# Hybrid transformer layer: gated recurrence, two attentions, convolutional FFN, embedding gate

A Trainium2 kernel in Tile, and a series of changes to it. Each change is traced through the code, then its result is given.

`run_groups` walks the list `flat` of k-groups; each k-group loads weight chunks through `raw`, splits them into `wh` and `wl`, and issues matmuls for four `b` steps into `gpsum` banks. In the last k-group of a `Group`, the `evac` of each `b` runs one `b` step later through `later`. Every `b` step ends with one `tick`, which advances each generator in `bg` once: transposes, statistics, the recurrence `hgrn`, `prep` and `attention`. Most activations are [128, 512] tiles of the one tag `pg` in `pages`, and `mbank` hands out the four `mpsum` banks. Dependencies between engines follow from the order in which the code accesses the tiles, so a read must stand after its write in that order, and a slot returns after the last access to its tile.

## The inputs

The reference program's inputs, by name, type and shape:

~~~text
x: float32 [1, 512, 2048]
p: float32 [1, 1, 512, 256]
attn_norm: float32 [1, 2048]
w_in: float32 [1, 2048, 6662]
fox_bf: float32 [1, 6]
lb_logits: float32 [1, 512]
hgrn_onorm: float32 [1, 128]
fox_qnorm: float32 [1, 128]
fox_knorm: float32 [1, 128]
moba_qnorm: float32 [1, 128]
moba_knorm: float32 [1, 128]
w_out: float32 [1, 2048, 2048]
ffn_norm: float32 [1, 2048]
w_gate: float32 [1, 2048, 5632]
w_up: float32 [1, 2048, 5632]
conv_w: float32 [1, 3, 5632]
conv_b: float32 [1, 5632]
w_down: float32 [1, 5632, 2048]
ple_norm: float32 [1, 2048]
w_ple_gate: float32 [1, 2048, 2048]
w_ple_proj: float32 [1, 256, 2048]
~~~

## The kernel

This version passes the check below.

~~~python
import math
from contextlib import ExitStack
import concourse.bass as bass
import concourse.tile as tile
from concourse import mybir
from concourse._compat import with_exitstack
from concourse.masks import make_identity
F32 = mybir.dt.float32
F32R = mybir.dt.float32r
I32 = mybir.dt.int32
AF = mybir.ActivationFunctionType
ALU = mybir.AluOpType
AX = mybir.AxisListType
P = 128
T = 512
NT = T // P
D = 2048
KT = D // P
NB = 512
A_H, B_H, C_H = 4, 6, 6
D_FF = 5632
NJ = D_FF // NB
PLE = 256
EPS = 1e-6
TINY = 1e-30
NEG = -1e30
QSCALE = 128 ** -0.5
AQ, AFC, AI, AG = 0, 512, 1024, 1536
BQ, BK, BV, BF_ = 2048, 2816, 3584, 4352
CQ, CK, CV = 4358, 5126, 5894
CHUNK = 1056
class Group:
    def __init__(self, form, w, rows, cols, act, kts, evac, need=None, kpg=4, kpc=2):
        self.form, self.w, self.rows, self.cols, self.act = form, w, rows, cols, act
        self.n = sum(n for _, n in cols)
        self.evac = evac
        self.need = need
        self.kgs = [kts[i : i + kpg] for i in range(0, len(kts), kpg)]
        self.kpc = kpc
        self.ps = None
@with_exitstack
def hybrid_layer_kernel(
    ctx: ExitStack,
    tc: tile.TileContext,
    x, p, attn_norm, w_in, fox_bf, lb_logits, hgrn_onorm, fox_qnorm, fox_knorm,
    moba_qnorm, moba_knorm, w_out, ffn_norm, w_gate, w_up, conv_w, conv_b, w_down,
    ple_norm, w_ple_gate, w_ple_proj, out, dbg=None,
):
    nc = tc.nc
    PE, ACT, DVE, POOL, SP = nc.tensor, nc.scalar, nc.vector, nc.gpsimd, nc.sync
    x, p, out = x[0], p[0, 0], out[0]
    w_in, w_out, w_gate, w_up = w_in[0], w_out[0], w_gate[0], w_up[0]
    w_down, w_ple_gate, w_ple_proj = w_down[0], w_ple_gate[0], w_ple_proj[0]
    wpool = ctx.enter_context(tc.tile_pool(name="wpool", bufs=4))
    pages = ctx.enter_context(tc.tile_pool(name="pages", bufs=67))
    cpool = ctx.enter_context(tc.tile_pool(name="cpool", bufs=1))
    spool = ctx.enter_context(tc.tile_pool(name="spool", bufs=40))
    bpool = ctx.enter_context(tc.tile_pool(name="bpool", bufs=2))
    dpool = ctx.enter_context(tc.tile_pool(name="dpool", bufs=1, space=bass.MemoryType.DRAM))
    gpsum = ctx.enter_context(tc.tile_pool(name="gpsum", bufs=4, space=bass.MemoryType.PSUM))
    mpsum = ctx.enter_context(tc.tile_pool(name="mpsum", bufs=4, space=bass.MemoryType.PSUM))
    ctx.enter_context(tc.manual_schedule())
    uid = [0]
    def name(s):
        uid[0] += 1
        return f"{s}_{uid[0]}"
    def page(s="pg", dt=F32):
        return pages.tile([P, NB], dt, tag="pg", name=name(s))
    def small(s="sm"):
        return spool.tile([P, 16], F32, tag="sm", name=name(s))
    def const(shape, s, dt=F32):
        return cpool.tile(shape, dt, tag=s, name=s)
    def mbank():
        return mpsum.tile([P, NB], F32, tag="m", name=name("m"))
    def tap(key, ap):
        if dbg is not None and key in dbg:
            SP.dma_start(dbg[key], ap)
    ident = const([P, P], "ident")
    make_identity(nc, ident)
    ones = const([P, P], "ones")
    POOL.memset(ones, 1.0)
    neghalf = const([P, 16], "neghalf")
    POOL.memset(neghalf, -0.5)
    def rsqrt(y, a, n):
        t = small("nt")
        POOL.tensor_tensor(y[:, :n], a[:, :n], neghalf[:, :n], op=ALU.pow)
        POOL.tensor_tensor(t[:, :n], y[:, :n], y[:, :n], op=ALU.mult)
        POOL.tensor_tensor(t[:, :n], t[:, :n], a[:, :n], op=ALU.mult)
        POOL.tensor_scalar(t[:, :n], t[:, :n], -0.5, 1.5, op0=ALU.mult, op1=ALU.add)
        POOL.tensor_tensor(y[:, :n], y[:, :n], t[:, :n], op=ALU.mult)
    groups = []
    bg = []
    later = []
    def tick():
        for g in list(bg):
            try:
                next(g)
            except StopIteration:
                bg.remove(g)
    def drain(*gens):
        for g in gens:
            while g in bg:
                try:
                    next(g)
                except StopIteration:
                    bg.remove(g)
    chunks = []
    wstate = {"dma": 0, "split": 0}
    class Chunk:
        pass
    def chunk_dma(c):
        g = c.g
        c.raw = wpool.tile([P, CHUNK], F32, tag="raw", name=name("raw"), bufs=3)
        v = c.raw[:, : c.nk * g.n].rearrange("p (k n) -> p k n", k=c.nk)
        o = 0
        r0 = g.rows(c.kts[0])
        for c0, n in g.cols:
            SP.dma_start(
                v[:, :, o : o + n],
                g.w[r0 : r0 + c.nk * P, c0 : c0 + n].rearrange("(k p) n -> p k n", p=P),
            )
            o += n
    def chunk_split(c):
        m = c.nk * c.g.n
        c.h = wpool.tile([P, CHUNK], F32R, tag="wh", name=name("wh"), bufs=4)
        c.l = wpool.tile([P, CHUNK], F32R, tag="wl", name=name("wl"), bufs=4)
        ACT.copy(c.h[:, :m], c.raw[:, :m])
        DVE.tensor_tensor(c.l[:, :m], c.raw[:, :m], c.h[:, :m].bitcast(F32), op=ALU.subtract)
        c.raw = None
    def advance_dma(upto):
        while wstate["dma"] < min(upto, len(chunks)):
            chunk_dma(chunks[wstate["dma"]])
            wstate["dma"] += 1
    def advance_split(upto):
        while wstate["split"] < min(upto, len(chunks)):
            advance_dma(wstate["split"] + 1)
            chunk_split(chunks[wstate["split"]])
            wstate["split"] += 1
            advance_dma(wstate["split"] + 3)
    def run_groups(on_start=None):
        flat = []
        for g in groups:
            for i, kts in enumerate(g.kgs):
                cs = []
                for a in range(0, len(kts), g.kpc):
                    c = Chunk()
                    c.g, c.kts, c.nk = g, kts[a : a + g.kpc], len(kts[a : a + g.kpc])
                    c.i = len(chunks)
                    chunks.append(c)
                    cs.append(c)
                flat.append((g, i, kts, cs))
        on_start()
        for n, (g, i, kts, cs) in enumerate(flat):
            last = i == len(g.kgs) - 1
            if g.need:
                g.need(kts)
            advance_split(cs[-1].i + 1)
            nxt = flat[n + 1][3] if n + 1 < len(flat) else []
            if i == 0:
                g.ps = [None] * 4
            for b in range(4):
                if b * len(nxt) % 4 == 0 and b * len(nxt) // 4 < len(nxt):
                    advance_split(nxt[b * len(nxt) // 4].i + 1)
                if i == 0:
                    g.ps[b] = gpsum.tile([P, NB], F32, tag="g", name=name("g"))
                ps = g.ps[b]
                for c in cs:
                    vh = c.h[:, : c.nk * g.n].rearrange("p (k n) -> p k n", k=c.nk)
                    vl = c.l[:, : c.nk * g.n].rearrange("p (k n) -> p k n", k=c.nk)
                    for k, kt in enumerate(c.kts):
                        ah, al = g.act(kt)
                        st = i == 0 and kt == kts[0]
                        sp = last and kt == kts[-1]
                        if g.form == 1:
                            wh, wl = vh[:, k, b * P : b * P + P], vl[:, k, b * P : b * P + P]
                            PE.matmul(ps, wh, ah, start=st, stop=False)
                            PE.matmul(ps, wh, al, start=False, stop=False)
                            PE.matmul(ps, wl, ah, start=False, stop=sp)
                        else:
                            o = ps[:, : g.n]
                            th, tl = ah[:, b * P : b * P + P], al[:, b * P : b * P + P]
                            PE.matmul(o, th, vh[:, k, :], start=st, stop=False)
                            PE.matmul(o, th, vl[:, k, :], start=False, stop=False)
                            PE.matmul(o, tl, vh[:, k, :], start=False, stop=sp)
                while later:
                    later.pop(0)()
                if last:
                    later.append(lambda g=g, b=b, ps=ps: g.evac(b, ps))
                tick()
            if last:
                g.ps = None
        while later:
            later.pop(0)()
        while bg:
            tick()
    def rows_to_columns(parts, s):
        n = sum(r for _, r in parts)
        raw = page(s)
        POOL.memset(raw[:, :P], 0.0)
        o = 0
        for ap, r in parts:
            ACT.dma_start(raw[o : o + r, :P], ap)
            o += r
        ps = mbank()
        PE.transpose(ps[:, :P], raw[:, :P], ident)
        t = const([P, n], s)
        DVE.tensor_copy(t, ps[:, :n])
        return t
    def rows(ap, r):
        return ap.rearrange("o (r c) -> (o r) c", c=P) if r > 1 else ap
    xp = [[None] * 4 for _ in range(4)]
    def load_x(c):
        for t in range(NT):
            xp[t][c] = page("x")
            SP.dma_start(xp[t][c], x[t * P : t * P + P, c * NB : c * NB + NB])
    load_x(0)
    gains = rows_to_columns(
        [
            (rows(attn_norm, KT), KT), (rows(ffn_norm, KT), KT), (rows(ple_norm, KT), KT),
            (rows(lb_logits, A_H), A_H), (hgrn_onorm, 1), (fox_qnorm, 1), (fox_knorm, 1),
            (moba_qnorm, 1), (moba_knorm, 1),
        ],
        "gains",
    )
    g_attn, g_ffn, g_ple = gains[:, 0:KT], gains[:, KT : 2 * KT], gains[:, 2 * KT : 3 * KT]
    lbl = gains[:, 48:52]
    g_on, g_fq, g_fk, g_mq, g_mk = (gains[:, 52 + i : 53 + i] for i in range(5))
    state = {}
    class Act:
        def __init__(self, gain):
            self.gain = gain
            self.h, self.l = [None] * KT, [None] * KT
            self.ss = const([P, 4, 4], name("ss"))
            self.rstd = const([P, 4], name("rstd"))
            self.rb = None
            self.done = 0
            self.stats = 0
        def get(self, kt):
            return self.h[kt], self.l[kt]
        def turn(self, kt, src):
            c, o = kt // 4, (kt % 4) * P
            ps = mbank()
            for t in range(NT):
                PE.transpose(ps[:, t * P : t * P + P], src[t][c][:, o : o + P], ident)
            self.h[kt], self.l[kt] = page("ah", F32R), page("al", F32R)
            gk = self.gain[:, kt : kt + 1]
            ACT.activation(self.h[kt], ps, AF.Copy, scale=gk)
            DVE.scalar_tensor_tensor(
                self.l[kt], ps, gk, self.h[kt].bitcast(F32), op0=ALU.mult, op1=ALU.subtract
            )
            self.done += 1
        def stat(self, t, c, src):
            junk = page("junk")
            ACT.activation(junk, src[t][c], AF.Square, accum_out=self.ss[:, t, c : c + 1])
        def finish(self):
            a = small("a")
            DVE.tensor_reduce(a[:, :4], self.ss, axis=AX.X, op=ALU.add)
            POOL.tensor_scalar(a[:, :4], a[:, :4], 1.0 / D, EPS, op0=ALU.mult, op1=ALU.add)
            rsqrt(self.rstd, a, 4)
            self.stats = 1
        def broadcast(self):
            dg = page("dg")
            for t in range(NT):
                DVE.tensor_scalar(dg[:, t * P : t * P + P], ident, self.rstd[:, t : t + 1], None, op0=ALU.mult)
            ps = mbank()
            for t in range(NT):
                PE.matmul(ps[:, t * P : t * P + P], ones, dg[:, t * P : t * P + P], start=True, stop=True)
            self.rb = page("rb")
            DVE.tensor_copy(self.rb, ps)
        def stat_gen(self, src, c):
            for t in range(NT):
                self.stat(t, c, src)
                yield
        def turn_gen(self, src, c):
            for k in range(4):
                self.turn(4 * c + k, src)
                yield
        def finish_gen(self, rb):
            self.finish()
            yield
            if rb:
                self.broadcast()
                yield
    aT, cT, eT = Act(g_attn), Act(g_ffn), Act(g_ple)
    def need_turned(act):
        def need(kts):
            while act.done <= kts[-1]:
                assert bg
                tick()
        return need
    lb, oml = const([P, A_H], "lb"), const([P, A_H], "oml")
    def lower_bounds():
        m, e, s = small("lbm"), small("lbe"), small("lbs")
        n = A_H
        DVE.tensor_copy(m[:, :n], lbl)
        DVE.tensor_tensor(e[:, :n], lbl, m[:, :n], op=ALU.subtract)
        ACT.activation(e[:, :n], e[:, :n], AF.Exp)
        DVE.reciprocal(s[:, :n], e[:, :n])
        DVE.tensor_tensor(e[:, :n], e[:, :n], s[:, :n], op=ALU.mult)
        DVE.tensor_tensor(lb, e[:, :n], e[:, :n], op=ALU.subtract)
        DVE.tensor_scalar(oml, lb, -1.0, 1.0, op0=ALU.mult, op1=ALU.add)
    a_q, a_f, a_k, a_v, a_g = ([None] * 4 for _ in range(5))
    mix = [None] * KT
    mixh, mixl = [None] * KT, [None] * KT
    lvl = {}
    def level_masks():
        for h in (1, 2, 4, 8, 16, 32, 64):
            nb = 64 // h
            mf = page("mf")
            v = mf[:, :256].rearrange("p (j b r) -> p j b r", j=4, r=h)
            POOL.memset(mf[:, :256], 1.0)
            POOL.affine_select(
                out=v, in_=v, pattern=[[0, 4], [-2 * h, nb], [0, h]], compare_op=ALU.is_ge,
                fill=0.0, base=0, channel_multiplier=1,
            )
            POOL.affine_select(
                out=v, in_=v, pattern=[[0, 4], [2 * h, nb], [0, h]], compare_op=ALU.is_ge,
                fill=0.0, base=h - 1, channel_multiplier=-1,
            )
            key = len(lvl) % 2
            if key == 0:
                state["mi"] = pages.tile([P, NB], I32, tag="pg", name=name("mi"))
            mi = state["mi"]
            POOL.tensor_copy(mi[:, key * 256 : key * 256 + 256], mf[:, :256])
            lvl[h] = mi[:, key * 256 : key * 256 + 256]
            yield
    def evac_ai(b, ps):
        a_v[b] = page("av")
        ACT.activation(a_v[b], ps, AF.Copy, scale=aT.rstd[:, b : b + 1])
    def evac_aq(b, ps):
        a_q[b] = page("aq")
        DVE.tensor_tensor(a_q[b], ps, aT.rb, op=ALU.mult)
        ACT.activation(a_q[b], a_q[b], AF.Silu)
    def evac_af(b, ps):
        z, f, k = page("z"), page("af"), page("ak")
        DVE.tensor_tensor(z, ps, aT.rb, op=ALU.mult)
        ACT.activation(f, z, AF.Sigmoid)
        ACT.activation(k, z, AF.Sigmoid, scale=-1.0)
        DVE.tensor_scalar(f, f, oml[:, b : b + 1], lb[:, b : b + 1], op0=ALU.mult, op1=ALU.add)
        DVE.tensor_scalar(f, f, TINY, None, op0=ALU.max)
        DVE.tensor_scalar(k, k, oml[:, b : b + 1], None, op0=ALU.mult)
        a_f[b], a_k[b] = f, k
        if b == 3:
            bg.append(state.setdefault("A", hgrn()))
    def evac_ag(b, ps):
        a_g[b] = page("ag")
        ACT.activation(a_g[b], ps, AF.Silu, scale=aT.rstd[:, b : b + 1])
    def hgrn():
        for h in range(A_H):
            q, f, k = a_q[h], a_f[h], a_k[h]
            a_q[h] = a_f[h] = a_k[h] = None
            es = slice(h * P, h * P + P)
            dg, o1, o2 = page("adg"), page("ao1"), page("ao2")
            ps = mbank()
            for j in range(NT):
                s = slice(j * P, j * P + P)
                PE.matmul(ps[:, s], k[:, s], q[:, s], start=True, stop=True)
            yield
            DVE.tensor_tensor(
                dg.rearrange("p (j t) -> p j t", j=4), ps.rearrange("p (j t) -> p j t", j=4),
                ident.unsqueeze(1).to_broadcast([P, 4, P]), op=ALU.mult,
            )
            POOL.tensor_tensor(q, q, f, op=ALU.mult)
            tot = f
            yield
            b = 1
            while b <= 256:
                n = T // (2 * b)
                qv = q.rearrange("p (n two r) -> p n two r", two=2, r=b)
                kv = k.rearrange("p (n two r) -> p n two r", two=2, r=b)
                ps = mbank()
                if b <= 64:
                    nl = n // 4
                    for j in range(NT):
                        PE.matmul(
                            ps[:, j * 64 : j * 64 + 64], k[:, j * P : j * P + P],
                            qv[:, j * nl : (j + 1) * nl, 1, :], start=True, stop=True,
                        )
                elif b == 128:
                    PE.matmul(ps[:, 0:128], k[:, 0:128], q[:, 128:256], start=True, stop=True)
                    PE.matmul(ps[:, 128:256], k[:, 256:384], q[:, 384:512], start=True, stop=True)
                else:
                    PE.matmul(ps[:, 0:256], k[:, 0:128], q[:, 256:512], start=True, stop=True)
                    PE.matmul(ps[:, 256:512], k[:, 128:256], q[:, 256:512], start=True, stop=True)
                if b < 256:
                    tv = tot[:, : 2 * n].rearrange("p (n two) -> p n two", two=2)
                    POOL.tensor_tensor(
                        qv[:, :, 1, :], qv[:, :, 1, :], tv[:, :, 0:1].to_broadcast([P, n, b]), op=ALU.mult
                    )
                    DVE.tensor_tensor(
                        kv[:, :, 0, :], kv[:, :, 0, :], tv[:, :, 1:2].to_broadcast([P, n, b]), op=ALU.mult
                    )
                    if b < 128:
                        nt_ = page("tot") if n > 16 else small("tot")
                        POOL.tensor_tensor(nt_[:, :n], tv[:, :, 0], tv[:, :, 1], op=ALU.mult)
                        tot = nt_
                yield
                if b <= 64:
                    DVE.copy_predicated(
                        dg.rearrange("p (n two r) -> p n two r", two=2, r=b)[:, :, 1, :],
                        lvl[b].rearrange("p (n r) -> p n r", r=b),
                        ps[:, :256].rearrange("p (n r) -> p n r", r=b),
                    )
                elif b == 128:
                    ACT.copy(o1[:, :256], ps[:, :256])
                else:
                    ACT.copy(o2, ps)
                b *= 2
            yield
            while "ag" not in state:
                yield
            blk = {}
            for j in range(NT):
                blk[j, j] = dg[:, j * P : j * P + P]
            blk[1, 0], blk[3, 2] = o1[:, 0:128], o1[:, 128:256]
            blk[2, 0], blk[3, 0], blk[2, 1], blk[3, 1] = (o2[:, i * P : i * P + P] for i in range(4))
            ps = mbank()
            for i in range(NT):
                for j in range(i + 1):
                    PE.matmul(ps[:, i * P : i * P + P], blk[i, j], a_v[j][:, es], start=j == 0, stop=j == i)
            yield
            sq, st, rs = page("asq"), small("ast"), small("ars")
            ACT.activation(sq, ps, AF.Square)
            DVE.tensor_reduce(st[:, :4], sq.rearrange("p (i e) -> p i e", i=4), axis=AX.X, op=ALU.add)
            POOL.tensor_scalar(st[:, :4], st[:, :4], 1.0 / P, EPS, op0=ALU.mult, op1=ALU.add)
            rsqrt(rs, st, 4)
            on = page("aon")
            for i in range(NT):
                s = slice(i * P, i * P + P)
                DVE.scalar_tensor_tensor(
                    on[:, s], ps[:, s], rs[:, i : i + 1], a_g[i][:, es], op0=ALU.mult, op1=ALU.mult
                )
            yield
            yield
            ps = mbank()
            for i in range(NT):
                PE.transpose(ps[:, i * P : i * P + P], on[:, i * P : i * P + P], ident)
            yield
            mix[h] = page("mixa")
            ACT.activation(mix[h], ps, AF.Copy, scale=g_on)
            tap(f"mix{h}", mix[h])
            yield
        lvl.clear()
    units = [
        dict(heads=[("C", 0), ("C", 1), ("B", 4), ("B", 5)]),
        dict(heads=[("B", 0), ("B", 1), ("B", 2), ("B", 3)]),
        dict(heads=[("C", 2), ("C", 3), ("C", 4), ("C", 5)]),
    ]
    def columns(heads, b0, c0):
        r = []
        for kind, i in heads:
            a = (b0 if kind == "B" else c0) + i * P
            if r and r[-1][0] + r[-1][1] == a:
                r[-1] = (r[-1][0], r[-1][1] + P)
            else:
                r.append((a, P))
        return r
    fox = {}
    def fox_constants():
        fox["bf"] = const([P, B_H], "bf")
        SP.dma_start(fox["bf"], fox_bf.to_broadcast([P, B_H]))
        fox["z"] = const([P, 4, B_H], "foxz")
        yield
    def fox_gates():
        z = fox["z"].rearrange("p t h -> p (t h)")
        n = 4 * B_H
        a, m = const([P, n], "foxa"), const([P, n], "foxm")
        DVE.scalar_tensor_tensor(a, z, -1.0, z, op0=ALU.mult, op1=ALU.max)
        ACT.activation(a, a, AF.Exp, scale=-1.0)
        ACT.activation(a, a, AF.Ln, bias=1.0)
        DVE.tensor_scalar(m, z, 0.0, None, op0=ALU.min)
        lf = page("lf")
        POOL.memset(lf, 0.0)
        DVE.tensor_tensor(
            lf.rearrange("p (t c) -> p t c", t=4)[:, :, :B_H], m.rearrange("p (t h) -> p t h", t=4),
            a.rearrange("p (t h) -> p t h", t=4), op=ALU.subtract,
        )
        tri = page("tri")
        POOL.memset(tri, 1.0)
        POOL.affine_select(
            out=tri, in_=tri, pattern=[[1, T]], compare_op=ALU.is_ge, fill=0.0, base=0, channel_multiplier=-1
        )
        yield
        yield
        ps = mbank()
        for j in range(NT):
            PE.matmul(ps[:, j * P :], lf[:, j * P : j * P + P], tri[:, : T - j * P], start=j == 0, stop=j == NT - 1)
        yield
        ft = page("ft")
        DVE.tensor_copy(ft, ps)
        fox["d"] = dpool.tile([B_H, T], F32, tag="fd", name="fd")
        SP.dma_start(fox["d"], ft[:B_H, :])
        yield
        ps = mbank()
        for i in range(NT):
            PE.transpose(ps[:, i * P : i * P + P], ft[:, i * P : i * P + P], ident)
        yield
        fox["f"] = const([P, 4, B_H], "foxf")
        DVE.tensor_copy(fox["f"], ps.rearrange("p (t c) -> p t c", t=4)[:, :, :B_H])
        yield
    def moba_constants():
        di, dm = pages.tile([P, NB], I32, tag="pg", name="di"), page("dm")
        POOL.iota(di, pattern=[[1, NB]], base=-(NB - P), channel_multiplier=-1)
        POOL.tensor_copy(dm, di)
        POOL.affine_select(
            out=dm, in_=dm, pattern=[[-1, NB]], compare_op=ALU.is_ge, fill=NEG, base=NB - P, channel_multiplier=1
        )
        fox["dm"] = dm
        yield
    def evac_qk(u, key):
        def evac(b, ps):
            t = page("nat")
            ACT.copy(t, ps)
            u.setdefault(key, [None] * 4)[b] = t
            if b == 3:
                g = prep(u, key)
                u["prep" + key] = g
                bg.append(g)
        return evac
    def evac_v(u, lo, n, gates=False, last=True):
        def evac(b, ps):
            v = u.setdefault("v", [None] * 4)
            if v[b] is None:
                v[b] = page("v")
            ACT.activation(v[b][:, lo : lo + n], ps[:, :n], AF.Copy, scale=aT.rstd[:, b : b + 1])
            if gates:
                DVE.scalar_tensor_tensor(
                    fox["z"][:, b, :], ps[:, n : n + B_H], aT.rstd[:, b : b + 1], fox["bf"],
                    op0=ALU.mult, op1=ALU.add,
                )
            if b == 3:
                if gates:
                    bg.append(fox_gates())
                if last:
                    u["vdone"] = True
        return evac
    def prep(u, key):
        nat = u[key]
        heads = u["heads"]
        st, c = small("qst"), small("qc")
        for t in range(NT):
            sq = page("qsq")
            ACT.activation(sq, nat[t], AF.Square)
            DVE.tensor_reduce(st[:, 4 * t : 4 * t + 4], sq.rearrange("p (h e) -> p h e", h=4), axis=AX.X, op=ALU.add)
            if t % 2:
                yield
        r2 = small("r2")
        rb = aT.rstd.unsqueeze(2).to_broadcast([P, 4, 4])
        POOL.tensor_tensor(r2[:, :4], aT.rstd, aT.rstd, op=ALU.mult)
        stv, cv = st.rearrange("p (t h) -> p t h", t=4), c.rearrange("p (t h) -> p t h", t=4)
        POOL.tensor_tensor(stv, stv, r2[:, :4].unsqueeze(2).to_broadcast([P, 4, 4]), op=ALU.mult)
        POOL.tensor_scalar(st, st, 1.0 / P, EPS, op0=ALU.mult, op1=ALU.add)
        rsqrt(c, st, 16)
        POOL.tensor_tensor(cv, cv, rb, op=ALU.mult)
        yield
        for t in range(NT):
            v = nat[t].rearrange("p (h e) -> p h e", h=4)
            DVE.tensor_tensor(v, v, c[:, 4 * t : 4 * t + 4].unsqueeze(2).to_broadcast([P, 4, P]), op=ALU.mult)
            if t % 2:
                yield
        res = u[key + "T"] = [None] * 4
        prev = None
        for h in range(4):
            ps = mbank()
            for t in range(NT):
                PE.transpose(ps[:, t * P : t * P + P], nat[t][:, h * P : h * P + P], ident)
            if prev:
                prev()
            kind = heads[h][0]
            def ev(h=h, ps=ps, kind=kind):
                r = page(key + "T")
                if key == "q":
                    DVE.tensor_scalar(
                        r, ps, g_fq if kind == "B" else g_mq, QSCALE, op0=ALU.mult, op1=ALU.mult
                    )
                else:
                    ACT.activation(r, ps, AF.Copy, scale=g_fk if kind == "B" else g_mk)
                res[h] = r
            prev = ev
            yield
        prev()
        u[key] = None
        yield
        if key == "k":
            u["attn"] = attention(u)
            bg.append(u["attn"])
    def attention(u):
        heads = u["heads"]
        tiles = [(h, i) for h in range(4) for i in range(NT)]
        S, Pt, Tp, pts, hv, pvs = {}, {}, {}, {}, {}, {}
        slopes = {}
        def setup(h):
            kind, idx = heads[h]
            qT, kT = u["qT"][h], u["kT"][h]
            if kind == "B":
                fb = page("fb")
                SP.dma_start(fb, fox["d"][idx : idx + 1, :].to_broadcast([P, T]))
                hv[h] = fb
            else:
                kb, pen = small("kb"), small("pen")
                DVE.tensor_reduce(kb[:, 0:1], kT[:, :256], axis=AX.X, op=ALU.add)
                DVE.tensor_scalar(kb[:, 0:1], kb[:, 0:1], 1.0 / 256, None, op0=ALU.mult)
                hv[h] = (kb, pen)
        def gate(h):
            kind, idx = heads[h]
            if kind == "C":
                kb, pen = hv[h]
                qT = u["qT"][h]
                ps = mbank()
                for i in (2, 3):
                    PE.matmul(ps[:, i : i + 1], qT[:, i * P : i * P + P], kb[:, 0:1], start=True, stop=True)
                DVE.tensor_scalar(
                    pen[:, 2:4], ps[:, 2:4], NEG / 2 * QSCALE, NEG, op0=ALU.is_le, op1=ALU.mult
                )
        def bias(n):
            h, i = tiles[n]
            kind, idx = heads[h]
            w = (i + 1) * P
            b = page("bias")
            if kind == "B":
                ACT.activation(b[:, :w], hv[h][:, :w], AF.Identity, scale=-1.0, bias=fox["f"][:, i, idx : idx + 1])
                POOL.affine_select(
                    out=b[:, i * P : w], in_=b[:, i * P : w], pattern=[[-1, P]], compare_op=ALU.is_ge,
                    fill=NEG, base=0, channel_multiplier=1,
                )
            else:
                sl = 2.0 ** (-8.0 * (idx + 1) / C_H)
                dm = fox["dm"][:, NB - w :]
                if i < 2:
                    DVE.tensor_scalar(b[:, :w], dm, sl, None, op0=ALU.mult)
                else:
                    DVE.tensor_scalar(
                        b[:, :256], dm[:, :256], sl, hv[h][1][:, i : i + 1], op0=ALU.mult, op1=ALU.add
                    )
                    DVE.tensor_scalar(b[:, 256:w], dm[:, 256:], sl, None, op0=ALU.mult)
            Pt[n] = b
        def scores(n):
            h, i = tiles[n]
            S[n] = mbank()
            PE.matmul(
                S[n][:, : (i + 1) * P], u["qT"][h][:, i * P : i * P + P], u["kT"][h][:, : (i + 1) * P],
                start=True, stop=True,
            )
            if i == 3:
                u["qT"][h] = u["kT"][h] = None
        def softmax(n):
            h, i = tiles[n]
            w = (i + 1) * P
            b = Pt[n][:, :w]
            s = small("sx")
            DVE.tensor_tensor_reduce(
                out=b, in0=S.pop(n)[:, :w], in1=b, scale=-1.0, scalar=-3.0 * NEG, op0=ALU.add, op1=ALU.min,
                accum_out=s[:, 0:1],
            )
            ACT.activation(b, b, AF.Exp, scale=-1.0, bias=s[:, 0:1], accum_out=s[:, 1:2])
            DVE.reciprocal(s[:, 2:3], s[:, 1:2])
            DVE.tensor_scalar(b, b, s[:, 2:3], None, op0=ALU.mult)
        def turn(n):
            h, i = tiles[n]
            Tp[n] = mbank()
            for j in range(i + 1):
                PE.transpose(Tp[n][:, j * P : j * P + P], Pt[n][:, j * P : j * P + P], ident)
            Pt[n] = None
        def turned(n):
            h, i = tiles[n]
            if i == 0:
                pts[h] = bpool.tile([P, 4, T], F32, tag="pt", name=name("pt"))
            ACT.copy(
                pts[h][:, : i + 1, i * P : i * P + P],
                Tp.pop(n)[:, : (i + 1) * P].rearrange("p (j t) -> p j t", t=P),
            )
        def pv(h):
            while "vdone" not in u:
                yield
            pvs[h] = mbank()
            for j in range(NT):
                PE.matmul(
                    pvs[h][:, j * P :], u["v"][j][:, h * P : h * P + P], pts[h][:, j, j * P :],
                    start=j == 0, stop=j == NT - 1,
                )
        def finish(h):
            kind, idx = heads[h]
            kt = (A_H if kind == "B" else A_H + B_H) + idx
            ps = pvs.pop(h)
            if u.get("split"):
                mixh[kt], mixl[kt] = page("mh", F32R), page("ml", F32R)
                ACT.copy(mixh[kt], ps)
                DVE.tensor_tensor(mixl[kt], ps, mixh[kt].bitcast(F32), op=ALU.subtract)
            else:
                mix[kt] = page("mix")
                DVE.tensor_copy(mix[kt], ps)
                tap(f"mix{kt}", mix[kt])
        setup(0)
        yield
        for n in range(len(tiles) + 4):
            if n < len(tiles):
                h, i = tiles[n]
                if i == 0:
                    gate(h)
                scores(n)
                bias(n)
            if 0 <= n - 2 < len(tiles):
                turned(n - 2)
            if n >= 7 and (n - 7) % 4 == 0 and (n - 7) // 4 < 4:
                finish((n - 7) // 4)
            yield
            if 0 <= n - 1 < len(tiles):
                turn(n - 1)
            if n < len(tiles):
                softmax(n)
                if i == 2 and h < 3:
                    setup(h + 1)
            if n >= 6 and (n - 6) % 4 == 0 and (n - 6) // 4 < 4:
                yield from pv((n - 6) // 4)
            yield
    def split_mix(kts):
        for kt in kts:
            mixh[kt], mixl[kt] = page("mh", F32R), page("ml", F32R)
            ACT.copy(mixh[kt], mix[kt])
            DVE.tensor_tensor(mixl[kt], mix[kt], mixh[kt].bitcast(F32), op=ALU.subtract)
            mix[kt] = None
            yield
    hp = [[None] * 4 for _ in range(4)]
    def load_h(c):
        for t in range(NT):
            hp[t][c] = page("h")
            SP.dma_start(hp[t][c], x[t * P : t * P + P, c * NB : c * NB + NB])
            yield
    def evac_o1(c):
        def evac(b, ps):
            DVE.tensor_tensor(hp[b][c], ps, hp[b][c], op=ALU.add)
        return evac
    def evac_o2(c):
        def evac(b, ps):
            DVE.tensor_tensor(hp[b][c], ps, hp[b][c], op=ALU.add)
            if b == 3:
                bg.append(cT.turn_gen(hp, c))
                bg.append(stats_then(cT, c, True))
        return evac
    def stats_then(act, c, rb):
        yield from act.stat_gen(hp, c)
        if c == 3:
            yield from act.finish_gen(rb)
    conv = {}
    gg = {}
    hid = {}
    def conv_constants():
        r = lambda ap: ap.rearrange("o (r c) -> (o r) c", c=P)
        n = D_FF // P
        conv["w01"] = rows_to_columns([(r(conv_w[0][0:1]), n), (r(conv_w[0][1:2]), n)], "cw01")
        conv["w2b"] = rows_to_columns([(r(conv_w[0][2:3]), n), (r(conv_b), n)], "cw2b")
        yield
    def conv_col(k, ct):
        n = D_FF // P
        if k < 2:
            return conv["w01"][:, k * n + ct : k * n + ct + 1]
        return conv["w2b"][:, (k - 2) * n + ct : (k - 2) * n + ct + 1]
    def evac_gate(j):
        def evac(b, ps):
            ct = 4 * j + b
            z, y = page("z"), page("y")
            DVE.tensor_tensor(z, ps, cT.rb, op=ALU.mult)
            ACT.activation(y, z, AF.Identity, scale=conv_col(2, ct), bias=conv_col(3, ct))
            DVE.scalar_tensor_tensor(
                y[:, 1:], z[:, : T - 1], conv_col(1, ct), y[:, 1:], op0=ALU.mult, op1=ALU.add
            )
            DVE.scalar_tensor_tensor(
                y[:, 2:], z[:, : T - 2], conv_col(0, ct), y[:, 2:], op0=ALU.mult, op1=ALU.add
            )
            ACT.activation(y, y, AF.Gelu_apprx_tanh)
            POOL.tensor_tensor(y, y, cT.rb, op=ALU.mult)
            gg[j, b] = y
        return evac
    def evac_up(j):
        def evac(b, ps):
            y = gg.pop((j, b))
            DVE.tensor_tensor(y, ps, y, op=ALU.mult)
            hh, hl = page("hh", F32R), page("hl", F32R)
            ACT.copy(hh, y)
            DVE.tensor_tensor(hl, y, hh.bitcast(F32), op=ALU.subtract)
            hid[4 * j + b] = (hh, hl)
        return evac
    def evac_down(j, c):
        def evac(b, ps):
            DVE.tensor_tensor(hp[b][c], ps, hp[b][c], op=ALU.add)
            if b == 3 and j == NJ - 1:
                bg.append(eT.turn_gen(hp, c))
                bg.append(stats_then(eT, c, False))
        return evac
    ph, pl = [None] * 2, [None] * 2
    pp = {}
    def load_p():
        pt = [page("p") for _ in range(2)]
        for t in range(NT):
            SP.dma_start(pt[t // 2][:, (t % 2) * PLE : (t % 2) * PLE + PLE], p[t * P : t * P + P, :])
        yield
        yield
        for k in range(2):
            ps = mbank()
            for t in range(NT):
                o = (t % 2) * PLE + k * P
                PE.transpose(ps[:, t * P : t * P + P], pt[t // 2][:, o : o + P], ident)
            ph[k], pl[k] = page("ph", F32R), page("pl", F32R)
            ACT.copy(ph[k], ps)
            DVE.tensor_tensor(pl[k], ps, ph[k].bitcast(F32), op=ALU.subtract)
            yield
    def evac_pp(c):
        def evac(b, ps):
            pp[b, c] = page("pp")
            ACT.copy(pp[b, c], ps)
        return evac
    def evac_ple(c):
        def evac(b, ps):
            sg = page("sg")
            ACT.activation(sg, ps, AF.Sigmoid, scale=eT.rstd[:, b : b + 1])
            DVE.tensor_tensor(sg, sg, pp.pop((b, c)), op=ALU.mult)
            DVE.tensor_tensor(sg, sg, hp[b][c], op=ALU.add)
            hp[b][c] = None
            SP.dma_start(out[b * P : b * P + P, c * NB : c * NB + NB], sg)
        return evac
    allk = list(range(KT))
    krow = lambda kt: kt * P
    need_a = need_turned(aT)
    def spawn(*gens):
        def need(kts):
            for g in gens:
                bg.append(g)
            gens_list.extend(gens)
        gens_list = []
        return need
    def once(fn, base=None):
        done = []
        def need(kts):
            if base:
                base(kts)
            if not done:
                done.append(1)
                fn()
        return need
    def kg0(fn):
        return lambda kts: fn() if kts[0] == 0 else None
    groups.append(Group(2, w_in, krow, [(AI, NB)], aT.get, allk, evac_ai, need=need_a))
    groups.append(Group(1, w_in, krow, [(AQ, NB)], aT.get, allk, evac_aq))
    groups.append(Group(1, w_in, krow, [(AFC, NB)], aT.get, allk, evac_af))
    def evac_ag_last(b, ps):
        evac_ag(b, ps)
        if b == 3:
            state["ag"] = 1
    groups.append(Group(2, w_in, krow, [(AG, NB)], aT.get, allk, evac_ag_last))
    for n, u in enumerate(units):
        heads = u["heads"]
        need = None
        if n == 0:
            need = once(lambda: bg.extend([fox_constants(), moba_constants()]))
        if n == 1:
            need = once(lambda: drain(state["A"]))
        groups.append(Group(2, w_in, krow, columns(heads, BQ, CQ), aT.get, allk, evac_qk(u, "q"), need=need))
        groups.append(Group(2, w_in, krow, columns(heads, BK, CK), aT.get, allk, evac_qk(u, "k")))
        if n == 0:
            groups.append(
                Group(2, w_in, krow, [(BV + 4 * P, 2 * P + B_H)], aT.get, allk, evac_v(u, 256, 256, True, False), kpg=8, kpc=4)
            )
            groups.append(Group(2, w_in, krow, [(CV, 2 * P)], aT.get, allk, evac_v(u, 0, 256), kpg=8, kpc=4))
        else:
            groups.append(Group(2, w_in, krow, columns(heads, BV, CV), aT.get, allk, evac_v(u, 0, NB)))
    units[2]["split"] = True
    mk = lambda kt: (mixh[kt], mixl[kt])
    def start_out():
        drain(units[0]["attn"], units[1]["attn"])
        state["sm"] = split_mix([0, 1, 2, 3, 8, 9, 10, 11, 4, 5, 6, 7])
        bg.append(state["sm"])
        tick(), tick(), tick(), tick()
        bg.append(load_h(0))
    order1 = [0, 1, 2, 3, 8, 9, 10, 11, 4, 5, 6, 7]
    for c in range(4):
        def need(kts, c=c):
            if c == 0 and kts[0] == 0:
                start_out()
            while c == 0 and mixh[kts[-1]] is None:
                tick()
            if c < 3 and kts[0] == 8:
                bg.append(load_h(c + 1))
        groups.append(Group(2, w_out, krow, [(c * NB, NB)], mk, order1, evac_o1(c), need=need))
    for c in range(4):
        need = once(lambda: (drain(units[2]["attn"]), bg.append(conv_constants()))) if c == 0 else None
        groups.append(Group(2, w_out, krow, [(c * NB, NB)], mk, [12, 13, 14, 15], evac_o2(c), need=need))
    def ffn1(j, w, evac):
        groups.append(
            Group(1, w, krow, [(j * NB, NB)], cT.get, allk, evac(j), need=need_turned(cT) if j == 0 else None)
        )
    def ffn2(j):
        rows_ = lambda kt: kt * P
        for c in range(4):
            groups.append(
                Group(2, w_down, rows_, [(c * NB, NB)], hid.__getitem__, [4 * j + k for k in range(4)], evac_down(j, c))
            )
    ffn1(0, w_gate, evac_gate)
    ffn1(0, w_up, evac_up)
    for j in range(1, NJ):
        ffn1(j, w_gate, evac_gate)
        ffn2(j - 1)
        if j == NJ - 1:
            groups[-1].need = once(lambda: bg.append(load_p()))
        ffn1(j, w_up, evac_up)
    for c in range(4):
        groups.append(Group(2, w_ple_proj, krow, [(c * NB, NB)], lambda kt: (ph[kt], pl[kt]), [0, 1], evac_pp(c)))
    ffn2(NJ - 1)
    for c in range(4):
        groups.append(Group(2, w_ple_gate, krow, [(c * NB, NB)], eT.get, allk, evac_ple(c), need=need_turned(eT)))
    def start():
        advance_dma(2)
        load_x(1)
        advance_dma(3)
        load_x(2)
        load_x(3)
        lower_bounds()
        for kt in range(4):
            aT.turn(kt, xp)
        def rest():
            for kt in range(4, KT):
                aT.turn(kt, xp)
                yield
        def stats():
            for c in range(4):
                for t in range(NT):
                    aT.stat(t, c, xp)
                    if t % 2:
                        yield
        def fin():
            g = stats()
            bg.append(g)
            while g in bg:
                yield
            yield from aT.finish_gen(True)
            yield from level_masks()
        bg.append(rest())
        bg.append(fin())
    run_groups(start)
_INS = ['x', 'p', 'attn_norm', 'w_in', 'fox_bf', 'lb_logits', 'hgrn_onorm', 'fox_qnorm', 'fox_knorm',
        'moba_qnorm', 'moba_knorm', 'w_out', 'ffn_norm', 'w_gate', 'w_up', 'conv_w', 'conv_b', 'w_down',
        'ple_norm', 'w_ple_gate', 'w_ple_proj']
_OUTS = [((1, 512, 2048), 'float32')]
def kernel(**inputs):
    import numpy as _np
    import concourse.bacc as _bacc
    import concourse.tile as _tile
    from concourse import mybir as _mybir
    from concourse.bass_utils import run_bass_kernel_spmd as _run
    nc = _bacc.Bacc("TRN2", target_bir_lowering=False, num_devices=1)
    arrays, args = {}, []
    for name in _INS:
        a = _np.ascontiguousarray(inputs[name])
        arrays[f"in_{name}_dram"] = a
        args.append(nc.dram_tensor(f"in_{name}_dram", a.shape, _mybir.dt.from_np(a.dtype), kind="ExternalInput").ap())
    for i, (shape, dtype) in enumerate(_OUTS):
        dt = _mybir.dt.from_np(_np.dtype(dtype))
        args.append(nc.dram_tensor(f"out_{i}_dram", shape, dt, kind="ExternalOutput").ap())
    with _tile.TileContext(nc) as tc:
        hybrid_layer_kernel(tc, *args)
    r = _run(nc, [arrays], core_ids=[0])
    got = tuple(r.results[0][f"out_{i}_dram"] for i in range(len(_OUTS)))
    return got[0]
~~~

## The check

Each version is built for the chip and then run in the instruction-level simulator with its race detector on. The run must end, and the outputs must be finite and agree with the reference within bounds. A version can fail by a data race (a PSUM bank conflict among them), a semaphore race, a deadlock, NaN or inf, wrong values, a read of memory that it has not written, or a refusal by the build. The simulator fills memory that was never written with NaN and refuses most reads of bytes that still belong to an earlier tile. Tile gives a tile its slot at its first write; tiles of one tag take their slots in the order in which the code first writes them, while other ready work may be reordered; a deadlock over slots is found when the kernel is built.

## Change 1, to the kernel above

~~~diff
--- before.py
+++ after.py
@@ -852,8 +852,8 @@
         need = None
         if n == 0:
             need = once(lambda: bg.extend([fox_constants(), moba_constants()]))
-        if n == 1:
-            need = once(lambda: drain(state["A"]))
+        if n == 2:
+            vneed = once(lambda: (drain(state["A"]), bg.append(split_mix([0, 1, 2, 3]))))
         groups.append(Group(2, w_in, krow, columns(heads, BQ, CQ), aT.get, allk, evac_qk(u, "q"), need=need))
         groups.append(Group(2, w_in, krow, columns(heads, BK, CK), aT.get, allk, evac_qk(u, "k")))
         if n == 0:
@@ -862,21 +862,27 @@
             )
             groups.append(Group(2, w_in, krow, [(CV, 2 * P)], aT.get, allk, evac_v(u, 0, 256), kpg=8, kpc=4))
         else:
-            groups.append(Group(2, w_in, krow, columns(heads, BV, CV), aT.get, allk, evac_v(u, 0, NB)))
+            groups.append(
+                Group(2, w_in, krow, columns(heads, BV, CV), aT.get, allk, evac_v(u, 0, NB), need=vneed if n == 2 else None)
+            )
     units[2]["split"] = True
     mk = lambda kt: (mixh[kt], mixl[kt])
-    def start_out():
-        drain(units[0]["attn"], units[1]["attn"])
-        state["sm"] = split_mix([0, 1, 2, 3, 8, 9, 10, 11, 4, 5, 6, 7])
-        bg.append(state["sm"])
-        tick(), tick(), tick(), tick()
-        bg.append(load_h(0))
     order1 = [0, 1, 2, 3, 8, 9, 10, 11, 4, 5, 6, 7]
     for c in range(4):
         def need(kts, c=c):
             if c == 0 and kts[0] == 0:
-                start_out()
+                drain(units[0]["attn"])
+                bg.append(split_mix([8, 9, 10, 11]))
+                bg.append(load_h(0))
+            if c == 0 and kts[0] == 8:
+                units[1]["split"] = True
+                for kt in (4, 5, 6, 7):
+                    if mix[kt] is not None:
+                        bg.append(split_mix([kt]))
+            if c == 0 and kts[0] == 4:
+                drain(units[1]["attn"])
             while c == 0 and mixh[kts[-1]] is None:
+                if dbg: print("needmix", kts, state.get("run"))
                 tick()
             if c < 3 and kts[0] == 8:
                 bg.append(load_h(c + 1))
~~~

The change drains `state["A"]` at the last unit's V group instead of at unit 1's Q group, and splits `mix` pages piecewise rather than in `start_out`. Two things are to be checked: whether `pages` and `mpsum` always have a slot to free while `hgrn` overlaps later work, and whether each `mixh`/`mixl` of tiles 4 to 7 is written exactly once before the `w_out` matmuls read it.

Count steps as four times the index in `flat` plus `b`, with one `tick` each. `hgrn` starts at step 48, waits for `"ag"` until step 64, and at 17 advances a head ends at step 120. `pg` demand peaks at step 106: `aT` 32, masks 4, `a_v` 4, `a_g` 4, head 3's `q`, `k`, `dg` and two totals 5, `mix` 3, `dm` 1, `qT` 4, `kT` 4, `v` 4, `lf` and `tri` 2, which is 67 of 67. From step 112, where the drain used to stand, the demand stays within 62, and unit 1's first `nat` comes at step 125. In `mpsum`, `hgrn` holds one bank and `attention` at most `S`, `Tp` and a gate bank; `pv` first runs at step 121. Four banks suffice.

At `kts[0] == 8` the flag and the list are made together. A unit 1 head already finished has `mix[kt]` and gets one `split_mix([kt])`; an unfinished one leaves `mix[kt]` `None` and takes the `u.get("split")` branch. The next four ticks run the splits, and `drain(units[1]["attn"])` finishes the rest before tiles 4 to 7 are read.

Verdict: it passes the check.

Result: the version passed the check.

## Change 2, to the kernel above

~~~diff
--- before.py
+++ after.py
@@ -266,12 +266,14 @@
             for t in range(NT):
                 PE.matmul(ps[:, t * P : t * P + P], ones, dg[:, t * P : t * P + P], start=True, stop=True)
             self.rb = page("rb")
+            yield
             DVE.tensor_copy(self.rb, ps)
         def stat_gen(self, src, c):
             for t in range(NT):
                 self.stat(t, c, src)
                 yield
         def turn_gen(self, src, c):
+            yield
             for k in range(4):
                 self.turn(4 * c + k, src)
                 yield
@@ -279,7 +281,7 @@
             self.finish()
             yield
             if rb:
-                self.broadcast()
+                yield from self.broadcast()
                 yield
     aT, cT, eT = Act(g_attn), Act(g_ffn), Act(g_ple)
     def need_turned(act):
~~~

The change turns `broadcast` into a generator that yields between its matmuls and the copy into `rb`, and makes `turn_gen` yield once before its first turn. Two things are to be checked: whether `mpsum` can still serve every `mbank` request while `broadcast` holds `ps` across the yield, and whether `rb` is written before `evac_aq` and `evac_gate` read it.

For `aT`, `finish` runs in tick 11, the matmuls into `ps` in tick 12 and the copy in tick 13. `rest` turns tile 15 earlier in tick 12 and ends in tick 13 without asking for a bank. For `cT`, call step 0 the first `b` step of the first gate k-group, where `evac_o2(3)` appends its generators. `turn_gen` yields at step 0, turns at steps 1 to 4 and ends at 5; `stats_then` takes statistics at 0 to 3, runs `finish` at 4, the matmuls at 5 and the copy at 6. No turn falls between matmuls and copy, so `ps` holds one bank of four. `eT` passes `False` and never broadcasts.

`evac_aq` first runs at `b` = 1 of the eighth k-group, after tick 29; the copy stands in tick 13. `evac_gate` first runs at step 13, at `b` = 1 of the fourth gate k-group; the copy stands at step 6. The extra yield leaves all 16 tiles turned after step 4, while tiles 12 to 15 are needed at step 12.

Verdict: it passes the check.

Result: the version passed the check.

## Change 3, to the kernel above

~~~diff
--- before.py
+++ after.py
@@ -52,7 +52,7 @@
     w_in, w_out, w_gate, w_up = w_in[0], w_out[0], w_gate[0], w_up[0]
     w_down, w_ple_gate, w_ple_proj = w_down[0], w_ple_gate[0], w_ple_proj[0]
     wpool = ctx.enter_context(tc.tile_pool(name="wpool", bufs=4))
-    pages = ctx.enter_context(tc.tile_pool(name="pages", bufs=67))
+    pages = ctx.enter_context(tc.tile_pool(name="pages", bufs=60))
     cpool = ctx.enter_context(tc.tile_pool(name="cpool", bufs=1))
     spool = ctx.enter_context(tc.tile_pool(name="spool", bufs=40))
     bpool = ctx.enter_context(tc.tile_pool(name="bpool", bufs=2))
@@ -81,6 +81,7 @@
     POOL.memset(ones, 1.0)
     neghalf = const([P, 16], "neghalf")
     POOL.memset(neghalf, -0.5)
+    ACT.activation(ones[:, 0:1], neghalf[:, 0:1], AF.Copy, bias=1.0, scale=0.0)
     def rsqrt(y, a, n):
         t = small("nt")
         POOL.tensor_tensor(y[:, :n], a[:, :n], neghalf[:, :n], op=ALU.pow)
~~~

The change lowers the `pages` pool from 67 to 60 buffers and adds an ACT `Copy` that rewrites column 0 of `ones` from `neghalf`. Two things are to be checked: whether each `pg` tile's first write finds one of the 60 slots whose earlier tile has no access later in the code, and whether column 0 of `ones` is still 1.0 when `broadcast` multiplies by it.

With one `tick` per `b` step, `hgrn` starts at index 12 of `flat`, waits for `"ag"` until index 16, and takes 17 advances a head. At index 24, `b` = 0, head 2 issues its `b = 256` matmuls, and in that tick `prep(u, "k")` first writes `sq = page("qsq")`. Pages with accesses to come: `aT` 32, masks 4, `a_v` 4, `a_g` 4, head 3's `q`, `f`, `k` 3, head 2's `dg` and `o1` 2, `mix` 2, `dm` 1, `qT` 4, `nat` 4. That is 60 of 60.

`nat` waits for factors computed from `sq`; `dg` and `o1` for `o2`; the masks, `a_v`, `a_g` and `q`, `f`, `k` for head 3's pages; `qT` for `kT`; `dm` for the `bias` pages; `mix` for `mh`. All these are `pg` tiles behind `sq`. `aT` is read up to the last V group, but the four `gpsum` banks empty into `page("v")`, also behind `sq`. Weight copies queue behind the Square on ACT, so `raw`'s three slots stay held.

Column 0 of `ones` is 0.0 * -0.5 + 1.0 = 1.0 and is sound. No slot for `sq` can ever come free.

Verdict: it deadlocks.

Result: the version deadlocked.

~~~text
DeadlockException: Deadlock detected!
Tile raw_423_2450 (needed by I-2451, InstDMACopy from kernel.py::119) is waiting for a slot of tag 'raw' of pool 'wpool' (bufs=3); all of that tag's slots are held by raw_394_2271, raw_402_2323, raw_410_2373.
[cut]
~~~
